# A change to a kernel

A Trainium2 kernel in raw Bass. Each change is traced through the code before it is run; then its result is given, and at the end why.

## The inputs

From the reference program:

~~~python
D_MODEL = 1024
BATCH = 1
SEQ = 1024
DEPTH = 1
N_MEM = 256
ML_HEADS = 4
ML_DIM = 1024
ML_HEAD_DIM = ML_DIM // ML_HEADS
ML_CHUNK = 128
HG_EXPAND = 128
HG_DIM = 1024
HG_HEADS = HG_DIM // HG_EXPAND
HG_VDIM = HG_DIM // HG_HEADS
HG_CHUNK = 64
X_HEADS = 4
X_HEAD_DIM = D_MODEL // X_HEADS
D_FF = 2816
CONV_W = 3
EPS = 1e-6
IN_SPLITS = (2 * ML_DIM, ML_DIM, ML_DIM, 4 * ML_HEADS,
             HG_DIM, HG_DIM, HG_DIM, HG_DIM, HG_DIM,
             D_MODEL, D_MODEL)
IN_DIM = 4 * ML_DIM + 4 * ML_HEADS + 5 * HG_DIM + 2 * D_MODEL
kernel_name = "hybrid_mlstm_hgrn2_gated_merge_encoder"
_drawn_inputs = setup_inputs
def setup_inputs(seed: int = 0) -> dict:
    key = jax.random.key(seed)
    ks = jax.random.split(key, 26)
    f32 = jnp.float32
    def nrm(k, shape, scale):
        return jax.random.normal(k, shape, f32) * scale
    def gain(k, shape):
        return 1.0 + 0.02 * jax.random.normal(k, shape, f32)
    fbias_mask = jnp.array([0.0, 1.0, 0.0, 1.0], f32)[:, None]
    ml_gate_b = (fbias_mask * jnp.linspace(3.0, 6.0, ML_HEADS, dtype=f32)[None, :])[None] \
        + nrm(ks[6], (DEPTH, 4, ML_HEADS), 0.1)
    return {
        "x": nrm(ks[0], (BATCH, SEQ, D_MODEL), 1.0),
        "mem": nrm(ks[1], (BATCH, N_MEM, D_MODEL), 1.0),
        "norm_mix_g": gain(ks[2], (DEPTH, D_MODEL)),
        "w_in": nrm(ks[3], (DEPTH, D_MODEL, IN_DIM), D_MODEL ** -0.5),
        "ml_conv_w": nrm(ks[4], (DEPTH, CONV_W, 2 * ML_DIM), CONV_W ** -0.5),
        "ml_conv_b": nrm(ks[5], (DEPTH, 2 * ML_DIM), 0.02),
        "ml_gate_b": ml_gate_b,
        "ml_norm_g": gain(ks[7], (DEPTH, ML_DIM)),
        "hg_lb": nrm(ks[8], (2, DEPTH + 1, HG_DIM), 0.1),
        "hg_norm_g": gain(ks[9], (DEPTH, HG_DIM)),
        "w_branch_m": nrm(ks[10], (DEPTH, ML_DIM, D_MODEL), ML_DIM ** -0.5),
        "w_branch_h": nrm(ks[11], (DEPTH, HG_DIM, D_MODEL), HG_DIM ** -0.5),
        "w_out": nrm(ks[12], (DEPTH, D_MODEL, D_MODEL), D_MODEL ** -0.5),
        "norm_x_g": gain(ks[13], (DEPTH, D_MODEL)),
        "norm_mem_g": gain(ks[14], (DEPTH, D_MODEL)),
        "w_q_x": nrm(ks[15], (DEPTH, D_MODEL, D_MODEL), D_MODEL ** -0.5),
        "w_kv_x": nrm(ks[16], (DEPTH, D_MODEL, 2 * D_MODEL), D_MODEL ** -0.5),
        "w_o_x": nrm(ks[17], (DEPTH, D_MODEL, D_MODEL), D_MODEL ** -0.5),
        "norm_ffn_g": gain(ks[18], (DEPTH, D_MODEL)),
        "w_up": nrm(ks[19], (DEPTH, D_MODEL, 2 * D_FF), D_MODEL ** -0.5),
        "ffn_conv_w": nrm(ks[20], (DEPTH, CONV_W, D_FF), CONV_W ** -0.5),
        "ffn_conv_b": nrm(ks[21], (DEPTH, D_FF), 0.02),
        "w_down": nrm(ks[22], (DEPTH, D_FF, D_MODEL), D_FF ** -0.5),
        "norm_final_g": gain(ks[23], (D_MODEL,)),
    }
def setup_inputs(seed=0):
    import zlib
    import numpy as np
    out = dict(_drawn_inputs(seed))
    spreads = {}
    factors = {'norm_mix_g': 3.933,
     'ml_conv_b': 64.0,
     'ml_norm_g': 21.671,
     'hg_lb': 8.0,
     'hg_norm_g': 8.0,
     'norm_x_g': 8.0,
     'norm_mem_g': 8.0,
     'norm_ffn_g': 14.424,
     'ffn_conv_b': 19.316,
     'norm_final_g': 8.441}
    for name, (base, spread) in spreads.items():
        noise = np.random.default_rng([zlib.crc32(name.encode()), seed]).standard_normal(out[name].shape)
        drawn = base * np.exp(spread * noise) if base else spread * noise
        out[name] = __import__('jax').numpy.asarray(drawn.astype(out[name].dtype))
    for name, factor in factors.items():
        out[name] = (out[name] * factor).astype(out[name].dtype)
    return out
~~~

## The kernel

This version passes the check below. Parts that the changes do not touch are left out, as marked.

~~~python
from contextlib import ExitStack
import concourse.bass as bass
from concourse import mybir
ALU = mybir.AluOpType
ACT = mybir.ActivationFunctionType
F32 = mybir.dt.float32
F32R = mybir.dt.float32r
U8 = mybir.dt.uint8
AX_X = mybir.AxisListType.X
P = 128
D = 1024
T = 1024
M = 256
KT = D // P
NT = T // P
HALF = T // 2
BC = 256
FF = 2816
EPS = 1e-6
ML_HEADS, HG_HEADS, X_HEADS = 4, 8, 4
XN = 6
LEVELS = 7
ROWS = 36
BWD = 32
GATE_COL = 4096
HG_T_COL, HG_N_COL, MERGE_COL = 4112, 7184, 9232
class Blk:
    def __init__(self, base, i=0, step=0):
        self.base, self.i, self.step = base, i, step
        self.slot = base % 2
    def ahead(self, k):
        return Blk(self.base + k, self.i, self.step)
    def count(self, k=0):
        return self.i * self.step + (self.base + 1 + k) if self.step else self.base + 1 + k
    def slot_dmas(self):
        c = 16 * (self.base // 2 + 1)
        return self.i * (8 * self.step) + c if self.step else c
    def unit(self, u, k=0):
        c = FIRST_UNITS + 4 * (self.base - k - KV - 1) + u + 1
        return self.i * (4 * self.step) + c if self.step else c
# ... lines 41 to 44 left out
B_ML = B_HGN + 8
B_GATE = B_ML + 16
B_BRANCH = B_GATE + 8
B_OUT = B_BRANCH + 8
B_Q = B_OUT + 4
# ... lines 50 to 53 left out
class Group:
# ... lines 55 to 66 left out
    def unit(self, half, u, offset=0):
        return self.times(8, FIRST_UNITS + 4 * (B_FF - KV - 1 + half) + 8 * offset + u + 1)
class Line:
    def __init__(self, eng, sem):
        self.eng, self.sem, self.n = eng, sem, 0
# ... lines 72 to 75 left out
    def free(self, ins):
        self.n += 1
        ins.then_inc(self.sem, 1)
    def restart(self):
        self.eng.sem_clear(self.sem)
        self.n = 0
def signal(eng, ins, sem, value):
    ins.then_inc(sem, 1)
    eng.wait_ge(sem, value)
def view(t, off, *dims):
    a = t[:]
# ... lines 87 to 92 stand in the diff
    x, mem = A["x"][0], A["mem"][0]
    w_in = A["w_in"][0].rearrange("(k p) n -> p k n", p=P)
    def wk(name):
        return A[name][0].rearrange("(k p) n -> p k n", p=P)
    with ExitStack() as ctx:
        def sb(name, shape, dt=F32, c=ctx):
            return c.enter_context(nc.sbuf_tensor(name, shape, dt))
        def sem(name):
            return ctx.enter_context(nc.semaphore(name))
# ... lines 102 to 104 left out
        rowsD = dram("decay_rows", [2, ROWS, T])
        hT = dram("hg_T", [3072, T])
        hN = dram("hg_N", [T, 2048])
        mT = dram("ml_T", [2048, T])
        mN = dram("ml_N", [T, 2048])
# ... lines 110 to 114 left out
        attT_d = dram("attended_T", [D, T])
        kxT_d = dram("mem_keys_T", [D, M])
        vx_d = dram("mem_values", [M, D])
        ident = sb("ident", [P, P])
# ... lines 119 to 127 stand in the diff
        lb_h = sb("lb_h", [P, 2, 2])
# ... lines 129 to 133 left out
        fcw = colT[:, 134:200].rearrange("p (w k) -> p w k", w=3)
# ... lines 135 to 141 stand in the diff
        negh = sb("negh", [P, 1])
# ... lines 143 to 145 left out
        gcol = sb("gcol", [P, 2])
# ... lines 147 to 149 left out
        ev = sb("ev", [P, 4, HALF])
# ... lines 151 to 158 left out
        with ExitStack() as c:
            nb = norm_bufs("_0", c)
            gi = sb("gi", [ROWS, T], F32, c)
# ... lines 162 to 164 left out
            gw = sb("gw", [ROWS, 3, T], F32, c)
            greset = sb("greset", [ROWS, T], F32, c)
# ... lines 167 to 171 left out
            lmask_f = sb("lmask_f", [P, LEVELS, P], F32, c)
        with ExitStack() as c:
# ... lines 174 to 183 left out
            cv = sb("cv", [P, T], F32, c)
# ... lines 185 to 207 stand in the diff
                b_raw = sb("b_raw", [P, KT, T], F32, c1)
# ... lines 209 to 228 left out
        ps = ctx.enter_context(nc.psum_tensor("ps", [P, 8, 512], F32))
        psw = ps[:, :, :].rearrange("p b n -> p (b n)")
        const_ld, param_ld, g2_ld, ones_done, col_tr, col_ready, col_done, w_ld0 = [
            sem(n) for n in ("const_ld", "param_ld", "g2_ld", "ones_done", "col_tr", "col_ready", "col_done", "w_ld0")]
        w_ld1, w_hi, w_lo, unit_done, ev_done, st0, st1, kv_st0 = [
            sem(n) for n in ("w_ld1", "w_hi", "w_lo", "unit_done", "ev_done", "st0", "st1", "kv_st0")]
        kv_st1, nld0, nld1, g_ld, n_sq, n_rs, n_mul, n_tr = [
            sem(n) for n in ("kv_st1", "nld0", "nld1", "g_ld", "n_sq", "n_rs", "n_mul", "n_tr")]
        n_hi, n_lo, grow_ld, grow_dve, grow_act, g_tr, rows_st, act_line = [
            sem(n) for n in ("n_hi", "n_lo", "grow_ld", "grow_dve", "grow_act", "g_tr", "rows_st", "act_line")]
        dve_line, pool_line, h_qld, h_vld, h_sig, h_init, h_lv, h_upd = [
            sem(n) for n in ("dve_line", "pool_line", "h_qld", "h_vld", "h_sig", "h_init", "h_lv", "h_upd")]
        h_updy, h_yc, h_pred, h_diag, h_kdt, h_kd, h_u, h_s = [
# ... lines 242 to 253 stand in the diff
            sem(n) for n in ("gt_ld1", "gt_sig", "br_done", "br_st0", "br_st1", "kx_ld", "a_sc", "a_mx")]
        a_exp, a_nrm, a_tr, a_pt, a_att, a_ev, a_st, acc_ld = [
# ... lines 256 to 263 stand in the diff
        b_ld = [sem("b_ld%d" % k) for k in range(KT)]
        x_ld = [sem("x_ld%d" % k) for k in range(4)]
        res_add = sem("res_add")
        w_ld, st, kv_st, nld = (w_ld0, w_ld1), (st0, st1), (kv_st0, kv_st1), (nld0, nld1)
        gt_ld, br_st = (gt_ld0, gt_ld1), (br_st0, br_st1)
        block = ctx.enter_context(nc.Block())
# ... lines 270 to 277 stand in the diff
                    sp.wait_ge(w_lo, b.count(-2))
                sp.dma_start(w4[:, b.slot], src).then_inc(w_ld[b.slot], 16)
            def stream(base, count, col):
                with sp.Fori(0, count // 2) as i:
# ... lines 282 to 285 left out
            for w, (name, t) in enumerate(NORM0):
# ... lines 287 to 293 left out
                src = mem if name == "mem" else x
# ... lines 295 to 335 left out
        def _(pool):
# ... lines 337 to 368 left out
            for d in range(2):
                pool.dma_start(gi[BWD * d:BWD * d + 4], gT[8 * d:8 * d + 4, :]).then_inc(grow_ld, 16)
# ... lines 371 to 377 stand in the diff
            pool.wait_ge(grow_act, 4)
            pool.wait_ge(g_tr, 1)
            def load_q(h):
                for k in range(3):
                    r = h * P + k * D if isinstance(h, int) else pool.snap(h * P + k * D)
                    pool.dma_start(qfb[:, k], hT[at(r, P), :]).then_inc(h_qld, 16)
            def load_v(h):
                for k in range(2):
                    c = h * P + k * D if isinstance(h, int) else pool.snap(h * P + k * D)
                    pool.dma_start(vg[:, k], hN[:, at(c, P)].rearrange("(c p) n -> p c n", p=P)).then_inc(h_vld, 16)
# ... lines 388 to 411 left out
            with pool.Fori(1, HG_HEADS - 1) as h:
                hg_pool(h, False)
# ... lines 414 to 456 stand in the diff
            ml_pool(ML_HEADS - 1, False, True)
            def operand_loads(dst, src, tiles, loaded):
                for k in tiles:
                    pool.dma_start(dst[:, k], src[k * P:(k + 1) * P, :]).then_inc(loaded[k], 16)
            def gate_loads(q):
                j, kind, c = q // 4, 1 - q // 2 % 2, q % 2
                r = kind * D + j * BC + c * P
                pool.dma_start(gt[:, q % 2], mgT[r:r + P, :]).then_inc(gt_ld[q % 2], 16)
            pool.wait_ge(unit_done, Blk(B_GATE + 7).unit(3))
# ... lines 466 to 504 left out
        def _(act):
# ... lines 506 to 515 left out
            def unit_out(b, u):
                act.wait_ge(unit_done, b.unit(u))
                signal(act, act.activation(ev[:, u], ps[:, u], ACT.Copy), ev_done, b.unit(u))
# ... lines 519 to 616 left out
            def hg_act(h, step, last=False):
# ... lines 618 to 678 left out
                act.dma_start(yT_d[at(row, P), :], Yc[:]).then_inc(h_st, 16)
# ... lines 680 to 685 left out
            hg_act(0, 0)
# ... lines 687 to 693 stand in the diff
                rowy = act.snap(j * BC) if step else 0
                def gate_unit(k):
                    blk, u = b[k // 4], k % 4
# ... lines 697 to 703 stand in the diff
                def squares(s):
                    act.wait_ge(m_hm, j * NT + s + 1)
                    for d, c in ((0, s), (1, NT - 1 - s)):
                        ins = act.activation(sq[:, d], Hm[:, c], ACT.Square, accum_out=ss[:, 1, c:c + 1])
                        if d and s == NT - 1:
                            signal(act, ins, m_ss, j + 1)
                        elif d:
# ... lines 711 to 762 stand in the diff
                    act.wait_ge(b_ld[k], 16)
                else:
                    act.wait_ge(a_ld[k], 16 * max(o // KT, 1))
                signal(act, act.activation(hi[:, k], loaded[:, k], ACT.Copy), op_hi, o + 1)
# ... lines 767 to 889 left out
        def _(dve):
# ... lines 891 to 894 left out
            def norm_mul(w, bufs):
# ... lines 896 to 900 left out
                src = bufs["xt"][:, w % 2] if w < 10 else acc[:, (w - 10) % NT]
                slot, first = (w % 2, 0) if w < 10 else ((w - 10) % NT % XN, 10 + (w - 10) // NT * NT)
# ... lines 903 to 912 left out
            for w, (name, t) in enumerate(NORM0):
# ... lines 914 to 917 left out
                    split_lo(Blk(1))
# ... lines 919 to 925 stand in the diff
            signal(dve, dve.tensor_tensor(lb_raw[:, :, 1], lb_raw[:, :, 0], lb_raw[:, :, 1], ALU.subtract), col_done, 1)
# ... lines 927 to 1071 left out
                split_lo(Blk(B_HGN + j + 1))
            hg_dve(0, 0)
# ... lines 1074 to 1136 stand in the diff
                    ins = dve.scalar_tensor_tensor(Hm[:, c], Hm[:, c], rstd[:, 1, c:c + 1], mo[:, c], ALU.mult, ALU.mult)
                    if c < NT - 1:
# ... lines 1139 to 1145 stand in the diff
            ml_dve(ML_HEADS - 1, 2, True)
            def operand_lo(o, hi, lo, loaded):
# ... lines 1148 to 1263 left out
        def _(pe):
# ... lines 1265 to 1270 left out
            def half_T(b, u, part, op):
                c, t = u // 2, u % 2
                if part == 0:
                    wait_bank(b, u)
                    if u == 0:
                        pe.wait_ge(w_lo, b.count())
                ks = range(4 * part, 4 * part + 4)
                for k in ks:
                    for q, (sw, mw) in enumerate(((0, 0), (0, 1), (1, 0))):
                        ins = pe.matmul(ps[:, u], W[sw][:, b.slot, k, c * P:(c + 1) * P], op[mw][:, k, t * HALF:(t + 1) * HALF],
                                        start=k == 0 and q == 0, stop=k == KT - 1 and q == 2)
                if part:
                    ins.then_inc(unit_done, 1)
# ... lines 1284 to 1314 left out
            opA, opB = (a_hi, a_lo), (b_hi, b_lo)
            def norm_tr(w, bufs):
# ... lines 1317 to 1320 left out
                slot = w % 2 if w < 10 else (w - 10) % NT % XN
# ... lines 1322 to 1328 stand in the diff
                    pe.wait_ge(col_ready, 1)
                pe.wait_ge(w_lo, n + 1)
                if n >= 2:
                    pe.wait_ge(ev_done, n - 1)
# ... lines 1333 to 1353 left out
            for u in range(2):
# ... lines 1355 to 1358 left out
                ins.then_inc(unit_done, 1)
            for k in range(4):
                if k == 3:
                    pe.wait_ge(grow_dve, 3)
                    for q in range(3):
# ... lines 1364 to 1370 stand in the diff
                for j in range(2):
                    whole(half_T, Blk(B_HGT + j, i, 2), opA)
            with pe.Fori(0, 4) as i:
                for j in range(2):
                    whole(half_N, Blk(B_HGN + j, i, 2), opA)
            def hg_pe(h, step):
# ... lines 1377 to 1379 left out
                fill = iter([(half_T, bT, u, p) for u in range(4) for p in range(2)] + [(half_N, bN, u, p) for u in range(4) for p in range(2)])
                def dense(n=1):
                    for _ in range(n):
                        f, b, u, p = next(fill)
                        f(b, u, p, opA)
# ... lines 1385 to 1433 left out
                pe.wait_ge(h_y, h + 1)
                for c in range(NT):
                    ins = pe.transpose(pair(1, c), chunk(qs, c), ident[:])
                ins.then_inc(h_yt, 1)
                dense()
# ... lines 1439 to 1517 stand in the diff
                whole(half_T, Blk(B_BRANCH + n), opB if n % 2 else opA)
# ... lines 1519 to 1525 left out
            for j in range(X_HEADS):
# ... lines 1527 to 1532 left out
                fill = iter([(Blk(B_Q + j + 1), u, p) for u in range(4) for p in range(2)] if j + 1 < X_HEADS else [])
                def dense():
                    for f in fill:
                        half_T(*f, opA)
                        break
# ... lines 1538 to 1626 left out
    onehot = np.zeros((ROWS, ML_HEADS), np.float32)
    sel8 = np.zeros((ROWS, 8), np.float32)
    for j in range(ML_HEADS):
        onehot[j, j] = onehot[BWD + j, j] = 1.0
        sel8[j, j] = sel8[BWD + j, ML_HEADS + j] = 1.0
    dirsel = np.zeros((ROWS, 2, P), np.float32)
# ... lines 1633 to 1648 left out
~~~

## The check

Each version is built for the chip and then run in the instruction-level simulator with its race detector on. The run must end, and the outputs must be finite and agree with the reference within bounds. A version can fail by a data race, a semaphore race, a deadlock, NaN or inf, wrong values, a read of memory that it has not written, or a refusal by the build. The simulator fills memory that was never written with NaN and refuses most reads of bytes that still belong to an earlier tile.

## Change 1, to the kernel above

~~~diff
--- before.py
+++ after.py
@@ -87,6 +87,10 @@
     return bass.AP(a.tensor, off, [list(a.ap[0])] + [list(d) for d in dims])
 def at(i, n):
     return slice(i, i + n) if isinstance(i, int) else bass.ds(i, n)
+def half_view(t, h, n=T):
+    return view(t, h * n // 2, [n + n // 2 - h * n, 2], [1, n // 2])
+def half_chunks(t, h):
+    return view(t, h * HALF, [T + HALF - h * T, 2], [P, NT // 2], [1, P])
 def level_tot(l):
     return sum(2 * (T >> k) for k in range(1, l))
 def build(nc, A, out):
@@ -119,9 +123,7 @@
         lmask = sb("lmask", [P, LEVELS, P], U8)
         cmask = sb("cmask", [P, 2, P])
         ones = sb("ones", [P, P])
-        onehot = sb("onehot", [ROWS, ML_HEADS])
         sel8 = sb("sel8", [ROWS, 8])
-        dirsel = sb("dirsel", [ROWS, 2, P])
         gate_bias = sb("gate_bias", [ROWS, 2])
         lb = sb("lb", [P, 2, HG_HEADS])
         lb_rest = sb("lb_rest", [P, 2, HG_HEADS])
@@ -135,7 +137,8 @@
         cw = sb("cw", [P, 2, 4])
         cols = sb("cols", [P, 3, NT, 2, ML_HEADS])
         decb = sb("decb", [P, NT, 2, ML_HEADS])
-        hcol = sb("hcol", [P, 3, NT, 2])
+        hcol = sb("hcol", [P, 2, NT, 2])
+        icol = sb("icol", [P, 2, NT])
         hdec = sb("hdec", [P, NT, 2])
         ss = sb("ss", [P, 2, 8])
         rstd = sb("rstd", [P, 2, 8])
@@ -185,23 +188,19 @@
             cs = sb("cs", [P, T], F32, c)
             gv = cs[:].rearrange("p (c v) -> p c v", c=NT)
         with ExitStack() as c:
-            rows = sb("rows", [ROWS, 2, T], F32, c)
-            rsel = sb("rsel", [ROWS, 2, T], F32, c)
-            mo = sb("mo", [P, NT, BC], F32, c)
-            mv = sb("mv", [P, NT, BC], F32, c)
-            kw = sb("kw", [P, 2, BC], F32, c)
-            Dm = sb("Dm", [P, 2, P], F32, c)
             mq = sb("mq", [P, 2, T], F32, c)
             mk = sb("mk", [P, 2, T], F32, c)
+            Em = sb("Em", [P, 2, T], F32, c)
+            wrow = sb("wrow", [P, 2, T], F32, c)
+            mv = sb("mv", [P, NT, BC + 1], F32, c)
             kN = sb("kN", [P, NT, BC], F32, c)
+            mo = sb("mo", [P, NT, BC], F32, c)
             Hm = sb("Hm", [P, NT, BC], F32, c)
+            kw = sb("kw", [P, 2, 2, BC], F32, c)
+            qw = sb("qw", [P, 2, 2, 2, P], F32, c)
             C = sb("C", [P, 2, 2, BC + 1], F32, c)
-            inter = sb("inter", [P, 2, BC], F32, c)
-            num = sb("num", [P, 2, BC], F32, c)
             sq = sb("sq", [P, 2, BC], F32, c)
-            Em = sb("Em", [P, 2, P], F32, c)
-            Pm = sb("Pm", [P, 2, P], F32, c)
-            den = sb("den", [P, 4, 2], F32, c)
+            den = sb("den", [P, 2, 2], F32, c)
         with ExitStack() as c:
             b_hi = sb("b_hi", [P, KT, T], F32R, c)
             with ExitStack() as c1:
@@ -242,12 +241,14 @@
             sem(n) for n in ("h_updy", "h_yc", "h_pred", "h_diag", "h_kdt", "h_kd", "h_u", "h_s")]
         h_o, h_ss, h_sq, h_rs, h_gate, h_silu, h_y, h_yt = [
             sem(n) for n in ("h_o", "h_ss", "h_sq", "h_rs", "h_gate", "h_silu", "h_y", "h_yt")]
-        h_ytc, h_st, conv_rd, conv_sig, conv_st, m_rows_ld, m_kt, m_kn = [
-            sem(n) for n in ("h_ytc", "h_st", "conv_rd", "conv_sig", "conv_st", "m_rows_ld", "m_kt", "m_kn")]
-        m_sel, m_sc, m_arg, m_exp, m_p, m_kw, m_int, m_icp = [
-            sem(n) for n in ("m_sel", "m_sc", "m_arg", "m_exp", "m_p", "m_kw", "m_int", "m_icp")]
-        m_upf, m_cf, m_in, m_hm, m_upb, m_cb, m_ss, m_rs = [
-            sem(n) for n in ("m_upf", "m_cf", "m_in", "m_hm", "m_upb", "m_cb", "m_ss", "m_rs")]
+        h_ytc, h_st, conv_rd, conv_sig, conv_st, m_kt, m_kn, m_sel = [
+            sem(n) for n in ("h_ytc", "h_st", "conv_rd", "conv_sig", "conv_st", "m_kt", "m_kn", "m_sel")]
+        m_sc, m_arg, m_exp, m_p, m_kw, m_qw, m_in, m_hm = [
+            sem(n) for n in ("m_sc", "m_arg", "m_exp", "m_p", "m_kw", "m_qw", "m_in", "m_hm")]
+        m_uf, m_ub, m_c, m_ss, m_rs, m_q_ld, m_k_ld, m_one = [
+            sem(n) for n in ("m_uf", "m_ub", "m_c", "m_ss", "m_rs", "m_q_ld", "m_k_ld", "m_one")]
+        m_e_ld = [sem("m_e_ld%d" % k) for k in range(2)]
+        m_w_ld = [sem("m_w_ld%d" % k) for k in range(2)]
         m_og, m_y, m_yt, m_ytc, m_st, op_hi, op_lo, gt_ld0 = [
             sem(n) for n in ("m_og", "m_y", "m_yt", "m_ytc", "m_st", "op_hi", "op_lo", "gt_ld0")]
         gt_ld1, gt_sig, br_done, br_st0, br_st1, kx_ld, a_sc, a_mx = [
@@ -256,8 +257,8 @@
             sem(n) for n in ("a_exp", "a_nrm", "a_tr", "a_pt", "a_att", "a_ev", "a_st", "acc_ld")]
         f_conv, f_gelu, f_mul, f_hi, f_lo, f_dn, f_acc, fin_sq = [
             sem(n) for n in ("f_conv", "f_gelu", "f_mul", "f_hi", "f_lo", "f_dn", "f_acc", "fin_sq")]
-        fin_rs, fin_mul, fin_st, h_sgate, h_q, h_keys, h_ksum, m_qk_ld = [
-            sem(n) for n in ("fin_rs", "fin_mul", "fin_st", "h_sgate", "h_q", "h_keys", "h_ksum", "m_qk_ld")]
+        fin_rs, fin_mul, fin_st, h_sgate, h_q, h_keys, h_ksum = [
+            sem(n) for n in ("fin_rs", "fin_mul", "fin_st", "h_sgate", "h_q", "h_keys", "h_ksum")]
         m_v_ld, m_o_ld = [
             sem(n) for n in ("m_v_ld", "m_o_ld")]
         a_ld = [sem("a_ld%d" % k) for k in range(KT)]
@@ -270,8 +271,8 @@
         NORM0 = [("mem", t) for t in range(2)] + [("x", t) for t in (2, 3, 4, 5, 6, 7, 0, 1)]
         @block.sync
         def _(sp):
-            for t, name in ((ident, "c_ident"), (lmask_f, "c_lmask"), (cmask, "c_cmask"), (onehot, "c_onehot"),
-                            (sel8, "c_sel8"), (dirsel, "c_dirsel"), (greset, "c_reset")):
+            for t, name in ((ident, "c_ident"), (lmask_f, "c_lmask"), (cmask, "c_cmask"),
+                            (sel8, "c_sel8"), (greset, "c_reset")):
                 sp.dma_start(t[:], A[name]).then_inc(const_ld, 16)
             def weights(b, src):
                 if b.step or b.base >= 2:
@@ -371,7 +372,8 @@
                 pool.dma_start(gf[BWD * d:BWD * d + 4], gT[8 * d + 4:8 * d + 8, :]).then_inc(grow_ld, 16)
             pool.wait_ge(grow_dve, 2)
             pool.dma_start(rowsD[0], gbc[:]).then_inc(rows_st, 16)
-            pool.dma_start(rowsD[1], gi[:]).then_inc(rows_st, 16)
+            pool.wait_ge(grow_act, 2)
+            pool.dma_start(rowsD[1], gw[:, 0]).then_inc(rows_st, 16)
             pool.wait_ge(st[0], 16 * 13)
             pool.wait_ge(st[1], 16 * 12)
             pool.wait_ge(rows_st, 32)
@@ -414,43 +416,74 @@
             hg_pool(HG_HEADS - 1, True)
             def ml_cols(j, k):
                 return at(j * BC + k * D if isinstance(j, int) else pool.snap(j * BC + k * D), BC)
-            def load_qk(j):
-                for k, t in enumerate((mq, mk)):
-                    pool.dma_start(t[:], mT[ml_cols(j, k), :].rearrange("(k p) t -> p k t", p=P)).then_inc(m_qk_ld, 16)
+            def load_q(j):
+                pool.dma_start(mq[:], mT[ml_cols(j, 0), :].rearrange("(k p) t -> p k t", p=P)).then_inc(m_q_ld, 16)
+            def load_k(j):
+                pool.dma_start(mk[:], mT[ml_cols(j, 1), :].rearrange("(k p) t -> p k t", p=P)).then_inc(m_k_ld, 16)
+            def load_mv(j):
+                pool.dma_start(mv[:, :, 0:BC], mN[:, ml_cols(j, 0)].rearrange("(c p) n -> p c n", p=P)).then_inc(m_v_ld, 16)
+            def load_rows(dst, kind, j, h, loaded):
+                for d in range(2):
+                    r = BWD * d + j if isinstance(j, int) else pool.snap(j + BWD * d)
+                    o = HALF * (d ^ h)
+                    pool.dma_start(dst[:, d, o:o + HALF], rowsD[kind, at(r, 1), o:o + HALF].to_broadcast([P, HALF])).then_inc(loaded, 16)
             pool.wait_ge(conv_st, 256)
             pool.wait_ge(h_y, HG_HEADS)
-            load_qk(0)
+            load_k(0)
+            load_q(0)
+            pool.wait_ge(h_st, 128)
+            for h in range(2):
+                load_rows(Em, 0, 0, h, m_e_ld[h])
+            for h in range(2):
+                load_rows(wrow, 1, 0, h, m_w_ld[h])
+            signal(pool, pool.memset(mv[:, :, BC:BC + 1], 1.0), m_one, 1)
             pool.wait_ge(st[0], 16 * 29)
             pool.wait_ge(st[1], 16 * 28)
-            pool.wait_ge(h_st, 128)
-            pool.dma_start(rows[:, 0], rowsD[0]).then_inc(m_rows_ld, 16)
-            pool.dma_start(rows[:, 1], rowsD[1]).then_inc(m_rows_ld, 16)
-            def load_mv(j):
-                pool.dma_start(mv[:], mN[:, ml_cols(j, 0)].rearrange("(c p) n -> p c n", p=P)).then_inc(m_v_ld, 16)
+            load_mv(0)
             def ml_pool(j, first, last=False):
                 line.restart()
                 pool.wait_ge(m_kn, j + 1)
                 pool.wait_ge(m_sel, j + 1)
                 for s in range(NT):
+                    jump = NT - 1 - 2 * s
                     if s:
-                        pool.wait_ge(m_upb, j * NT + s)
-                    jump = NT - 1 - 2 * s
-                    pool.tensor_tensor(kw[:], view(kN, s * BC, [jump * BC, 2], [1, BC]),
-                                       view(hcol, 4 * NT + 2 * s, [2 * jump + 1, 2], [0, BC]), ALU.mult).then_inc(m_kw, 1)
+                        if s == 1:
+                            pool.wait_ge(m_q_ld, j * 16 + 16)
+                        if s in (1, NT // 2):
+                            pool.wait_ge(m_w_ld[s // 4], j * 32 + 32)
+                        if s >= 3:
+                            pool.wait_ge(m_in, j * NT + s - 1)
+                        pool.tensor_tensor(view(qw, s % 2 * 4 * P, [2 * P, 2], [P, 2], [1, P]),
+                                           view(mq, s * P, [jump * P, 2], [T, 2], [1, P]),
+                                           view(wrow, s * P, [T + jump * P, 2], [0, 2], [1, P]), ALU.mult).then_inc(m_qw, 1)
+                    if s < NT - 1:
+                        if s >= 2:
+                            pool.wait_ge(m_ub, j * (NT - 1) + s - 1)
+                        pool.tensor_tensor(kw[:, s % 2], view(kN, s * BC, [jump * BC, 2], [1, BC]),
+                                           view(hcol, 2 * NT + 2 * s, [2 * jump + 1, 2], [0, BC]), ALU.mult).then_inc(m_kw, 1)
                     if s == 0:
                         if not first:
                             pool.wait_ge(m_st, j * 16)
                         pool.dma_start(mo[:], mN[:, ml_cols(j, 1)].rearrange("(c p) n -> p c n", p=P)).then_inc(m_o_ld, 16)
+                        if not last:
+                            pool.wait_ge(m_sc, j + 1)
+                            load_k(j + 1)
+                    if s == NT // 2 and not last:
+                        pool.wait_ge(m_in, j * NT + NT // 2)
+                        load_rows(Em, 0, j + 1, 0, m_e_ld[0])
+                        pool.wait_ge(m_qw, j * (NT - 1) + NT // 2 - 1)
+                        load_rows(wrow, 1, j + 1, 0, m_w_ld[0])
                 if not last:
-                    pool.wait_ge(m_int, j * NT + NT)
-                    load_qk(j + 1)
-                    pool.wait_ge(m_upb, j * NT + NT)
+                    pool.wait_ge(m_qw, j * (NT - 1) + NT - 1)
+                    load_q(j + 1)
+                    load_rows(wrow, 1, j + 1, 1, m_w_ld[1])
+                    pool.wait_ge(m_in, j * NT + NT)
+                    load_rows(Em, 0, j + 1, 1, m_e_ld[1])
                     load_mv(j + 1)
                 pool.wait_ge(m_ss, j + 1)
                 line(pool.tensor_tensor(rstd[:, 1], ss[:, 1], per_ml[:].to_broadcast([P, 8]), ALU.mult))
                 line(pool.tensor_tensor(rstd[:, 1], rstd[:, 1], eps_col[:].to_broadcast([P, 8]), ALU.add))
                 signal(pool, pool.tensor_tensor(rstd[:, 1], rstd[:, 1], negh[:].to_broadcast([P, 8]), ALU.pow), m_rs, j + 1)
-            load_mv(0)
             ml_pool(0, True)
             with pool.Fori(1, ML_HEADS - 1) as j:
                 ml_pool(j, False)
@@ -687,7 +720,14 @@
             with act.Fori(1, HG_HEADS - 1) as h:
                 hg_act(h, 2)
             hg_act(HG_HEADS - 1, 2, True)
-            def ml_act(j, step):
+            def token_keys(j):
+                act.wait_ge(m_kt, j + 1)
+                signal(act, act.activation(kN[:].rearrange("p c k -> p (c k)"), psw[:, 2048:4096], ACT.Copy,
+                                           scale=BC ** -0.5), m_kn, j + 1)
+            def decay_exp(j, h):
+                act.wait_ge(m_arg, j * 2 + h + 1)
+                signal(act, act.activation(half_view(Em, h), half_view(Em, h), ACT.Exp), m_exp, j * 2 + h + 1)
+            def ml_act(j, step, last=False):
                 line.restart()
                 b = [Blk(B_GATE, j, step), Blk(B_GATE + 1, j, step)]
                 rowg = [[act.snap(j * (2 * BC) + k * BC + c * P) if step else k * BC + c * P for c in range(2)] for k in range(2)]
@@ -697,7 +737,8 @@
                     c = u // 2
                     if u % 2 == 0:
                         act.wait_ge(st[c], j * 32 + 16 * (29 - c + k // 4))
-                    unit_out(blk, u)
+                    act.wait_ge(unit_done, blk.unit(u))
+                    signal(act, act.activation(ev[:, u], ps[:, u % 2], ACT.Copy), ev_done, blk.unit(u))
                     if u % 2:
                         act.dma_start(mgT[at(rowg[k // 4][c], P), :].rearrange("p (u n) -> p u n", u=2),
                                       ev[:, 2 * c:2 * c + 2]).then_inc(st[c], 16)
@@ -711,52 +752,42 @@
                             line(ins)
                         else:
                             line.free(ins)
-                if not step:
-                    act.wait_ge(h_st, 128)
-                act.wait_ge(m_kt, j + 1)
-                signal(act, act.activation(kN[:].rearrange("p c k -> p (c k)"), psw[:, 2048:4096], ACT.Copy,
-                                           scale=BC ** -0.5), m_kn, j + 1)
-                act.wait_ge(m_sel, j + 1)
-                for s in range(NT):
-                    g = j * NT + s
-                    act.wait_ge(m_arg, g + 1)
-                    if s:
-                        act.wait_ge(m_p, g)
-                    signal(act, act.activation(Em[:], Dm[:], ACT.Exp), m_exp, g + 1)
-                    act.wait_ge(m_int, g + 1)
-                    if s:
-                        act.wait_ge(m_hm, g)
-                    for d, c in ((0, s), (1, NT - 1 - s)):
-                        ins = act.activation(inter[:, d], ps[:, 5, d * BC:(d + 1) * BC], ACT.Copy, scale=hcol[:, 0, c, d:d + 1])
-                        if d:
-                            signal(act, ins, m_icp, g + 1)
-                        else:
-                            line.free(ins)
+                for s in range(NT - 1):
                     if s == 1:
                         split_hi(b[1])
-                    if s not in (3, 7):
-                        gate_unit(s if s < 3 else s - 1)
                     if s == 5:
                         split_hi(b[1].ahead(1))
                     if s > NT // 2:
                         squares(s - 1)
-                act.wait_ge(m_o_ld, j * 16 + 16)
-                signal(act, act.activation(mo[:], mo[:], ACT.Sigmoid), m_og, j + 1)
+                    gate_unit(s)
+                    if s == 3:
+                        act.wait_ge(m_o_ld, j * 16 + 16)
+                        signal(act, act.activation(mo[:], mo[:], ACT.Sigmoid), m_og, j + 1)
+                    if s == NT // 2 and not last:
+                        decay_exp(j + 1, 0)
+                squares(NT - 2)
                 squares(NT - 1)
-                gate_unit(6)
+                if not last:
+                    token_keys(j + 1)
+                    decay_exp(j + 1, 1)
+                gate_unit(7)
                 act.wait_ge(m_yt, j + 1)
                 staged = mo[:].rearrange("p c n -> p (c n)").rearrange("p (k t) -> p k t", k=2)
                 for k in range(2):
-                    ins = act.activation(staged[:, k], psw[:, 2048 + k * D:2048 + (k + 1) * D], ACT.Copy, scale=gcol[:, k:k + 1])
+                    o = (2 + 4 * k) * 512
+                    ins = act.activation(staged[:, k], psw[:, o:o + D], ACT.Copy, scale=gcol[:, k:k + 1])
                     if k:
                         signal(act, ins, m_ytc, j + 1)
                     else:
                         line.free(ins)
                 act.dma_start(yT_d[at(rowy, BC), :].rearrange("(k p) t -> p k t", p=P), staged).then_inc(m_st, 16)
-                gate_unit(7)
+            for h in range(2):
+                decay_exp(0, h)
+            token_keys(0)
             ml_act(0, 0)
-            with act.Fori(1, ML_HEADS) as j:
+            with act.Fori(1, ML_HEADS - 1) as j:
                 ml_act(j, 2)
+            ml_act(ML_HEADS - 1, 2, True)
             def operand_hi(o, hi, loaded):
                 k = o % KT
                 if o // KT == 1:
@@ -919,7 +950,7 @@
                 if w >= 2:
                     split_lo(Blk(w))
                 norm_lo(w, t, a_hi, a_lo)
-            dve.wait_ge(const_ld, 112)
+            dve.wait_ge(const_ld, 80)
             dve.wait_ge(param_ld, 144)
             line(dve.tensor_copy(lmask[:], lmask_f[:]))
             dve.wait_ge(col_ready, 1)
@@ -1074,63 +1105,75 @@
             with dve.Fori(1, HG_HEADS - 1) as h:
                 hg_dve(h, 2)
             hg_dve(HG_HEADS - 1, 2, True)
-            dve.wait_ge(m_rows_ld, 32)
-            def ml_start(j):
-                line.free(dve.tensor_copy(hcol[:], cols[:, :, :, :, at(j, 1)].rearrange("p q c d o -> p q c (d o)")))
-                line.free(dve.tensor_copy(hdec[:], decb[:, :, :, at(j, 1)].rearrange("p c d o -> p c (d o)")))
-                line.free(dve.memset(C[:], 0.0))
-                signal(dve, dve.tensor_scalar(rsel[:], rows[:], onehot[:, at(j, 1)], None, ALU.mult), m_sel, j + 1)
+            def head_cols(j):
+                line.free(dve.tensor_copy(hcol[:], cols[:, 0:2, :, :, at(j, 1)].rearrange("p q c d o -> p q c (d o)")))
+                signal(dve, dve.tensor_copy(hdec[:], decb[:, :, :, at(j, 1)].rearrange("p c d o -> p c (d o)")), m_sel, j + 1)
+            def input_cols(j):
+                line(dve.tensor_copy(icol[:].rearrange("p d c -> p c d"), cols[:, 2, :, :, at(j, 1)].rearrange("p c d o -> p c (d o)")))
+            def decay_args(j, h):
+                dve.wait_ge(m_e_ld[h], j * 32 + 32)
+                line(dve.tensor_tensor(half_chunks(Em, h), half_chunks(Em, h),
+                                       view(icol, h * NT // 2, [NT + NT // 2 - h * NT, 2], [1, NT // 2], [0, P]), ALU.add))
+                signal(dve, dve.tensor_tensor(half_chunks(Em, h), half_chunks(Em, h),
+                                              view(cmask, 0, [P, 2], [0, NT // 2], [1, P]), ALU.min), m_arg, j * 2 + h + 1)
+            def decayed_scores(j, h):
+                if h == 0:
+                    dve.wait_ge(m_sc, j + 1)
+                dve.wait_ge(m_exp, j * 2 + h + 1)
+                signal(dve, dve.scalar_tensor_tensor(half_view(Em, h), view(ps, 2048 + h * 512, [512 - h * 1024, 2], [1, 512]), BC ** -0.5,
+                                                     half_view(Em, h), ALU.mult, ALU.mult), m_p, j * 2 + h + 1)
             def ml_dve(j, step, last=False):
                 line.restart()
                 b = [Blk(B_GATE, j, step), Blk(B_GATE + 1, j, step)]
+                decayed_scores(j, 0)
+                if not step:
+                    decayed_scores(j, 1)
+                else:
+                    decay_args(j, 1)
+                    decayed_scores(j, 1)
                 for s in range(NT):
                     g = j * NT + s
                     cf, cb = s, NT - 1 - s
-                    dve.wait_ge(m_sc, g + 1)
-                    if s:
-                        dve.wait_ge(m_exp, g)
-                    signal(dve, dve.scalar_tensor_tensor(Dm[:].rearrange("p d t -> p (d t)"), ps[:, 4, 2 * P:4 * P], 0.0,
-                                                         cmask[:].rearrange("p d t -> p (d t)"), ALU.min, ALU.add), m_arg, g + 1)
-                    dve.wait_ge(m_exp, g + 1)
-                    if s:
-                        dve.wait_ge(m_in, g)
-                    signal(dve, dve.scalar_tensor_tensor(Pm[:].rearrange("p d t -> p (d t)"), ps[:, 4, 0:2 * P], BC ** -0.5,
-                                                         Em[:].rearrange("p d t -> p (d t)"), ALU.mult, ALU.mult), m_p, g + 1)
+                    step_c = 2 * (cb - cf) + 1
                     dve.wait_ge(m_in, g + 1)
-                    step_c = 2 * (cb - cf) + 1
-                    line(dve.tensor_tensor(den[:, 0], ps[:, 6, 0:2], view(hcol, 2 * cf, [step_c, 2]), ALU.mult))
-                    line.free(dve.tensor_tensor(den[:, 1], den[:, 0], ps[:, 6, 2:4], ALU.add))
-                    for d, c in ((0, cf), (1, cb)):
-                        line.free(dve.scalar_tensor_tensor(C[:, d, :, BC:BC + 1], C[:, d, :, BC:BC + 1], hdec[:, c, d:d + 1],
-                                                           ps[:, 6, 4 + 2 * d:6 + 2 * d].rearrange("p (k n) -> p k n", k=2), ALU.mult, ALU.add))
-                    for d, c, done, sg in ((0, cf, m_upf, m_cf), (1, cb, m_upb, m_cb)):
-                        dve.wait_ge(done, g + 1)
-                        signal(dve, dve.scalar_tensor_tensor(C[:, d, :, 0:BC], C[:, d, :, 0:BC], hdec[:, c, d:d + 1],
-                                                             ps[:, 4 + d].rearrange("p (k n) -> p k n", k=2), ALU.mult, ALU.add), sg, g + 1)
-                    line(dve.scalar_tensor_tensor(den[:, 2], den[:, 1], -1.0, den[:, 1], ALU.mult, ALU.max))
-                    line(dve.tensor_tensor(den[:, 0], den[:, 2], view(hcol, 2 * NT + 2 * cf, [step_c, 2]), ALU.max))
-                    line(dve.reciprocal(den[:, 3], den[:, 0]))
-                    dve.wait_ge(m_icp, g + 1)
-                    line(dve.tensor_tensor(num[:].rearrange("p d n -> p (d n)"), inter[:].rearrange("p d n -> p (d n)"), ps[:, 7], ALU.add))
+                    raw_den = view(ps, 2 * 512 + BC, [512, 2])
+                    line(dve.scalar_tensor_tensor(den[:, 0], raw_den, -1.0, raw_den, ALU.mult, ALU.max))
+                    line(dve.tensor_tensor(den[:, 0], den[:, 0], view(hcol, 2 * cf, [step_c, 2]), ALU.max))
+                    line(dve.reciprocal(den[:, 1], den[:, 0]))
                     for d, c in ((0, cf), (1, cb)):
                         if s < NT // 2:
-                            ins = dve.tensor_scalar(Hm[:, c], num[:, d], den[:, 3, d:d + 1], None, ALU.mult)
+                            ins = dve.tensor_scalar(Hm[:, c], ps[:, 2 + d, 0:BC], den[:, 1, d:d + 1], None, ALU.mult)
                         else:
-                            ins = dve.scalar_tensor_tensor(Hm[:, c], num[:, d], den[:, 3, d:d + 1], Hm[:, c], ALU.mult, ALU.add)
+                            ins = dve.scalar_tensor_tensor(Hm[:, c], ps[:, 2 + d, 0:BC], den[:, 1, d:d + 1], Hm[:, c], ALU.mult, ALU.add)
                         if d:
                             signal(dve, ins, m_hm, g + 1)
                         else:
                             line.free(ins)
+                    if s < NT - 1:
+                        for d, c, done in ((0, cf, m_uf), (1, cb, m_ub)):
+                            dve.wait_ge(done, j * (NT - 1) + s + 1)
+                            u = ps[:, 4 + 2 * d:6 + 2 * d, 0:BC + 1]
+                            if s:
+                                ins = dve.scalar_tensor_tensor(C[:, d], C[:, d], hdec[:, c, d:d + 1], u, ALU.mult, ALU.add)
+                            else:
+                                ins = dve.tensor_copy(C[:, d], u)
+                            if d:
+                                signal(dve, ins, m_c, j * (NT - 1) + s + 1)
+                            else:
+                                line.free(ins)
                     if s == 1:
                         split_lo(b[1])
                         if step:
                             dve.wait_ge(m_ytc, j)
                         f2 = dve.snap(j * 2) if step else 0
                         line(dve.tensor_copy(gcol[:], ml_g[:, at(f2, 2)]))
+                    if s == NT // 2 and not last:
+                        input_cols(j + 1)
+                        decay_args(j + 1, 0)
                     if s == 5:
                         split_lo(b[1].ahead(1))
                 if not last:
-                    ml_start(j + 1)
+                    head_cols(j + 1)
                 dve.wait_ge(m_og, j + 1)
                 dve.wait_ge(m_rs, j + 1)
                 for c in range(NT):
@@ -1139,7 +1182,10 @@
                         line.free(ins)
                     else:
                         signal(dve, ins, m_y, j + 1)
-            ml_start(0)
+            head_cols(0)
+            input_cols(0)
+            for h in range(2):
+                decay_args(0, h)
             ml_dve(0, 0)
             with dve.Fori(1, ML_HEADS - 1) as j:
                 ml_dve(j, 2)
@@ -1322,7 +1368,7 @@
                 for k in range(KT):
                     ins = pe.transpose(psw[:, b0 + k * P:b0 + (k + 1) * P], bufs["xn"][:, slot, k * P:(k + 1) * P], ident[:])
                 ins.then_inc(n_tr, 1)
-            pe.wait_ge(const_ld, 112)
+            pe.wait_ge(const_ld, 80)
             def kv(n):
                 if n == 0:
                     pe.wait_ge(n_lo, 2)
@@ -1364,7 +1410,8 @@
                         for c in range(NT):
                             i = q * NT + c
                             o = (4 + i // 12) * 512 + (i % 12) * ROWS
-                            pe.transpose(psw[:, o:o + ROWS], gw[:, q, c * P:(c + 1) * P], ident[0:ROWS, 0:ROWS])
+                            src = gw[:, 1 + q] if q < 2 else gi
+                            pe.transpose(psw[:, o:o + ROWS], src[:, c * P:(c + 1) * P], ident[0:ROWS, 0:ROWS])
                     pe.matmul(ps[:, 6, 0:64], ones[0:ROWS, :], gds[:].rearrange("p c h -> p (c h)"), start=True, stop=True).then_inc(g_tr, 1)
                 whole(half_T, Blk(B_HGT + k), opA)
             with pe.Fori(2, 6) as i:
@@ -1439,79 +1486,87 @@
             hg_pe(0, 0)
             with pe.Fori(1, HG_HEADS) as h:
                 hg_pe(h, 2)
-            def ml_pe(j, step):
-                b = [Blk(B_GATE, j, step), Blk(B_GATE + 1, j, step)]
-                fill = iter([(b[k], u, p) for k in range(2) for u in range(4) for p in range(2)])
-                def dense(n=1):
-                    for _ in range(n):
-                        half_T(*next(fill), opA)
-                pe.wait_ge(m_qk_ld, j * 32 + 32)
-                if step:
-                    pe.wait_ge(m_ytc, j)
-                else:
-                    pe.wait_ge(h_ytc, HG_HEADS)
-                    pe.wait_ge(h_y, HG_HEADS)
+            def ml_scores(j):
+                pe.wait_ge(m_q_ld, j * 16 + 16)
+                pe.wait_ge(m_kn, j + 1)
+                for c in range(NT):
+                    o = 2048 + c * P
+                    for k in range(2):
+                        ins = pe.matmul(psw[:, o:o + P], mk[:, k, c * P:(c + 1) * P], mq[:, k, c * P:(c + 1) * P], start=k == 0, stop=k == 1)
+                ins.then_inc(m_sc, 1)
+            def ml_keys(j):
+                pe.wait_ge(m_k_ld, j * 16 + 16)
                 for c in range(NT):
                     for k in range(2):
                         o = 2048 + c * BC + k * P
                         ins = pe.transpose(psw[:, o:o + P], mk[:, k, c * P:(c + 1) * P], ident[:])
                 ins.then_inc(m_kt, 1)
-                dense()
+            def ml_pe(j, step, last=False):
+                b = [Blk(B_GATE, j, step), Blk(B_GATE + 1, j, step)]
+                fill = iter([(b[k], u, p) for k in range(2) for u in range(4) for p in range(2)])
+                def dense():
+                    b_, u, part = next(fill)
+                    c, t = u // 2, u % 2
+                    if part == 0:
+                        pe.wait_ge(ev_done, b_.unit(u - 2))
+                        if u == 0:
+                            pe.wait_ge(w_lo, b_.count())
+                    for k in range(4 * part, 4 * part + 4):
+                        for q, (sw, mw) in enumerate(((0, 0), (0, 1), (1, 0))):
+                            ins = pe.matmul(ps[:, u % 2], W[sw][:, b_.slot, k, c * P:(c + 1) * P], opA[mw][:, k, t * HALF:(t + 1) * HALF],
+                                            start=k == 0 and q == 0, stop=k == KT - 1 and q == 2)
+                    if part:
+                        ins.then_inc(unit_done, 1)
                 pe.wait_ge(m_v_ld, j * 16 + 16)
                 for s in range(NT):
-                    g = j * NT + s
-                    cs_ = (s, NT - 1 - s)
-                    tok = lambda t, k, c: t[:, k, c * P:(c + 1) * P]
-                    if s == 0:
-                        pe.wait_ge(m_kn, j + 1)
-                        pe.wait_ge(m_sel, j + 1)
-                    else:
-                        pe.wait_ge(m_cb, g)
-                    for d, c in enumerate(cs_):
-                        for k in range(2):
-                            pe.matmul(ps[:, 4, d * P:(d + 1) * P], tok(mk, k, c), tok(mq, k, c), start=k == 0, stop=k == 1)
-                    for d, c in enumerate(cs_):
-                        o = (2 + d) * P
-                        pe.matmul(ps[:, 4, o:o + P], dirsel[:, d], rsel[:, 0, c * P:(c + 1) * P], start=True, stop=False)
-                        ins = pe.matmul(ps[:, 4, o:o + P], rsel[:, 1, c * P:(c + 1) * P], dirsel[:, d], start=False, stop=True)
-                    ins.then_inc(m_sc, 1)
-                    for d, c in enumerate(cs_):
-                        for k in range(2):
-                            pe.matmul(ps[:, 5, d * BC:(d + 1) * BC], tok(mq, k, c), C[:, d, k, 0:BC], start=k == 0, stop=k == 1)
-                        for k in range(2):
-                            ins = pe.matmul(ps[:, 6, d:d + 1], tok(mq, k, c), C[:, d, k, BC:BC + 1], start=k == 0, stop=k == 1)
-                    ins.then_inc(m_int, 1)
+                    g, u7 = j * NT + s, j * (NT - 1) + s
+                    if s:
+                        pe.wait_ge(m_qw, u7)
+                        pe.wait_ge(m_c, u7)
+                        pe.wait_ge(m_hm, g)
+                        for d in range(2):
+                            for k in range(2):
+                                pe.matmul(ps[:, 2 + d, 0:BC + 1], qw[:, s % 2, d, k], C[:, d, k], start=k == 0, stop=False)
+                    elif step:
+                        pe.wait_ge(m_ytc, j)
+                    if s in (0, NT // 2):
+                        pe.wait_ge(m_p, j * 2 + s // 4 + 1)
+                    for d, c in ((0, s), (1, NT - 1 - s)):
+                        ins = pe.matmul(ps[:, 2 + d, 0:BC + 1], Em[:, d, c * P:(c + 1) * P], mv[:, c], start=s == 0, stop=True)
+                    ins.then_inc(m_in, 1)
                     dense()
-                    pe.wait_ge(m_kw, g + 1)
-                    for d in range(2):
-                        for k in range(2):
-                            pe.matmul(ps[:, 6, 4 + 2 * d + k:5 + 2 * d + k], kw[:, d, k * P:(k + 1) * P], ones[:, 0:1], start=True, stop=True)
-                    pe.wait_ge(m_p, g + 1)
-                    if s:
-                        pe.wait_ge(m_hm, g)
-                    for d, c in enumerate(cs_):
-                        pe.matmul(ps[:, 7, d * BC:(d + 1) * BC], Pm[:, d], mv[:, c], start=True, stop=True)
-                        ins = pe.matmul(ps[:, 6, 2 + d:3 + d], Pm[:, d], ones[:, 0:1], start=True, stop=True)
-                    ins.then_inc(m_in, 1)
-                    for d, c, done in ((0, cs_[0], m_upf), (1, cs_[1], m_upb)):
-                        if d:
-                            pe.wait_ge(m_icp, g + 1)
-                        for k in range(2):
-                            ins = pe.matmul(ps[:, 4 + d, k * BC:(k + 1) * BC], kw[:, d, k * P:(k + 1) * P], mv[:, c], start=True, stop=True)
-                        ins.then_inc(done, 1)
-                    if s % 2 == 0:
+                    if s < NT - 1:
+                        pe.wait_ge(m_kw, u7 + 1)
+                        if s == 0:
+                            pe.wait_ge(m_p, j * 2 + 2)
+                        for d, c, done in ((0, s, m_uf), (1, NT - 1 - s, m_ub)):
+                            for k in range(2):
+                                ins = pe.matmul(ps[:, 4 + 2 * d + k, 0:BC + 1], kw[:, s % 2, d, k * P:(k + 1) * P], mv[:, c], start=True, stop=True)
+                            ins.then_inc(done, 1)
                         dense()
-                dense(2)
+                if not last:
+                    ml_keys(j + 1)
+                dense()
+                if not last:
+                    ml_scores(j + 1)
                 pe.wait_ge(m_y, j + 1)
                 for k in range(2):
                     for c in range(NT):
-                        o = 2048 + k * D + c * P
+                        o = (2 + 4 * k) * 512 + c * P
                         ins = pe.transpose(psw[:, o:o + P], Hm[:, c, k * P:(k + 1) * P], ident[:])
                 ins.then_inc(m_yt, 1)
-                dense()
+            pe.wait_ge(h_ytc, HG_HEADS)
+            pe.wait_ge(h_y, HG_HEADS)
+            ml_keys(0)
+            ml_scores(0)
+            pe.wait_ge(ev_done, Blk(B_GATE).unit(-1))
+            pe.wait_ge(m_one, 1)
             ml_pe(0, 0)
-            with pe.Fori(1, ML_HEADS) as j:
+            with pe.Fori(1, ML_HEADS - 1) as j:
                 ml_pe(j, 2)
+            ml_pe(ML_HEADS - 1, 2, True)
+            pe.wait_ge(ev_done, Blk(B_BRANCH).unit(-1))
+            pe.wait_ge(m_ytc, ML_HEADS)
             first_T(Blk(B_BRANCH), opA, 0)
             first_T(Blk(B_BRANCH + 1), opB, KT)
             for n in range(2, 8):
~~~

### Trace

**Step 1. The diff in order.**
- `half_view`, `half_chunks`: per direction `d`, one half of `[P, 2, T]`, halves swapped between directions.
- Constants: `onehot`, `dirsel` dropped; `const_ld` 112 becomes 80. `hcol` has 2 kinds; `icol` is new.
- mLSTM scope: `Em`, `wrow` become `[P,2,T]`, `mv` gets a column, `kw` and `qw` are double-buffered; `rows`, `rsel`, `Dm`, `Pm`, `inter`, `num` go.
- Semaphores: `m_q_ld`, `m_k_ld`, `m_e_ld[2]`, `m_w_ld[2]`, `m_qw`, `m_uf`, `m_ub`, `m_c`, `m_one`.
- Pool: `rowsD[1]` from `gw[:, 0]`; new loads and `qw` products.
- Act: `token_keys`, `decay_exp`; gate units evacuated from banks 0 and 1.
- DVE: `decay_args`, `decayed_scores`; denominator, `Hm` and `C` straight from PSUM.
- PE: column transposes from `gw[:,1]`, `gw[:,2]`, `gi`; scores in banks 4–5, keys in 4–7, numerators in 2–3, updates in 4–7, y transposes in 2, 3, 6, 7.

**Step 2. Constants and space.** Five constant DMAs give 5 × 16 = 80, as awaited. The old scope held eight 8 KiB tiles plus about 15 KiB. The new one has eight, with `mv` at 8224 bytes, plus `kw` 4096, `qw` 4096, `C` 4112, `sq` 2048 and `den` 16. It is smaller.

**Step 3. Are the column kinds renumbered consistently?** Formerly `hcol` 0 scaled `inter`, 1 was the floor, 2 weighted the keys. Now transposes give 0 = `gw[:,1]` (floor), 1 = `gw[:,2]` (keys), 2 = `gi`. DVE takes the floor at `view(hcol, 2 * cf, ...)`, pool the weight at `2 * NT + 2 * s`, and `input_cols` takes `cols[:, 2`. `wrow` carries `gw[:,0]`, the former inter scale. All agree. Which write of `gw[:,0]` the count `grow_act` 2 covers is in lines left out.

**Step 4. Are the half views right?** h=0: offset 0, stride 1024+512 = 1536, so d=1 begins at its second half. h=1: offset 512, stride 512, so d=1 begins at 1024, its first half. The PSUM view for h=1 starts at 2560 with stride −512, so d=1 reads bank 4, chunks 0–3. `load_rows` uses `HALF * (d ^ h)`, the same split. Steps s=0..3 touch d0 chunks 0–3 and d1 chunks 7–4, hence h=0. `icol` strides are 12 and −4 + 8 = 4 for d, also right.

**Step 5. Decay values.** The old `min(x, 0) + cmask` becomes `min(x, cmask)`. For a mask of 0 or a very negative number, both exponentiate alike; the constant itself is not printed.

**Step 6. Does pool overwrite live operands?** `qw[s%2]` at s=3 waits `m_in` ≥ 8j+2, so PE step 1 has finished. `kw[s%2]` at s=2 waits `m_ub` ≥ 7j+1. At a head change, `m_in` ≥ 8j+8 covers both. `Em` half 0 is reloaded after 8j+4, half 1 after 8j+8; `wrow` half 0 after `m_qw` 7j+3, covering s=1..3. `mk` reloads after `m_sc` j+1, `mq` after both `m_sc` and `m_qw`. Each two-DMA half waits for the full 32 per head, which agrees with the Trainium skill's DMA page that only full counts mean landed data.

**Step 7. PSUM banks.** At s=0 update matmuls overwrite the scores in 4–5 only after `m_p` 2j+2, and yT in 6–7 after `m_ytc` j. At s≥1 they wait `m_c` 7j+s. Numerators in 2–3 wait `m_hm` 8j+s. `ml_keys(j+1)` follows the s=7 wait `m_c` 7j+7. `ml_scores(j+1)` waits `m_kn`, so `kN` has been evacuated before banks 4–5 are reused. Gate unit u waits for unit u−2, matching `u % 2`. On the first head the wait on `unit(-1)` frees banks 2 and 3. No pair stands unordered.

**Step 8. Gate counts and deadlock.** `dense` runs 8 + 7 + 1 = 16 times against 16 entries. At head end, act needs `m_kt` from `ml_keys(j+1)`, then `m_arg` 2(j+1)+2. DVE gives that after `m_sc` j+2, which PE raises after `m_kn`, given by act before that `m_arg` wait. The last `dense` is part 1 and has no wait. The s=7 `dense` waits unit 5, which act evacuated at its s=5. DVE's `m_y` needs `m_rs`, hence `squares(7)`, which precedes `token_keys`. No cycle appears. In mid-head, DVE at s=4 waits `m_e_ld[0]`, whose load needs only `m_in` 8j+4 and `m_qw` 7j+3, both already met.

**Step 9. First loads over the earlier scope.** `mk` and `mq` now sit in the first 16 KiB of their scope and load after `h_y` = 8 without `h_st`. PE still transposes `qs` after `h_y`. Where `qs` and `Yc` lie is in lines left out, so this remains a risk. `Em`, `wrow` and `mv` wait `h_st` 128, and act's dropped `h_st` wait is covered through `m_e_ld` → `m_arg`.

**Step 10. Is each new VectorE operand legal?** `decayed_scores` takes one tensor from PSUM and `Em` from SBUF. The `C` update takes `C` from SBUF and `u` from PSUM. The late `Hm` update takes one from each. The denominator differs:
`raw_den = view(ps, 2 * 512 + BC, [512, 2])`
`dve.scalar_tensor_tensor(den[:, 0], raw_den, -1.0, raw_den, ALU.mult, ALU.max)`
Both tensor inputs are PSUM, banks 2 and 3, column 256. The old line took `den[:, 1]` twice, an SBUF tile. The Trainium skill's PSUM page states that a VectorE instruction may take at most one tensor input from PSUM, and that with two the second reads as zeros with no error. These are tensor inputs, not pointer scalars, and no exempt pair applies.

**Step 11. What would follow on the chip?** The intended value is max(−x, x) = |x|. With the second input zero it is max(−x, 0). For a head with x = 5 and floor 0.1, the denominator becomes 0.1 instead of 5. Positive sums would be wrong at step 0 already. A builder check on operands would stop the kernel before it runs; whether one exists is not printed.

**Step 12. Weighing.** The two-PSUM denominator is present on every schedule and is met at build time if operand rules are checked. If the rule is only modelled, it yields wrong values; if neither, the version could pass. The unseen overlap in step 9 ranks below it. The forecast is a refusal by the build over the two PSUM inputs, with wrong values next.

Verdict before the run: the build refuses it (chance of passing: 32 in 100).

### Result

The version was refused by the build.

~~~text
AssertionError: scalar_tensor_tensor: in0 and in1 cannot both be in PSUM; an instruction reads at most one non-scalar input from PSUM (copy one to SBUF first)
  line 1701, in kernel: build(nc, aps, out)
  line 920, in build: @block.vector
  line 1189, in _: ml_dve(0, 0)
  line 1140, in ml_dve: line(dve.scalar_tensor_tensor(den[:, 0], raw_den, -1.0, raw_den, ALU.mult, ALU.max))
~~~

## Trying a fix

Step 10 of the trace found this fault: in0 and in1 of the refused scalar_tensor_tensor are both raw_den, column 256 of banks 2 and 3. A repair must leave one PSUM input per instruction; the floor from hcol can pair with each pass.

~~~diff
--- before.py
+++ after.py
@@ -1138,6 +1138,6 @@
                     dve.wait_ge(m_in, g + 1)
                     raw_den = view(ps, 2 * 512 + BC, [512, 2])
-                    line(dve.scalar_tensor_tensor(den[:, 0], raw_den, -1.0, raw_den, ALU.mult, ALU.max))
-                    line(dve.tensor_tensor(den[:, 0], den[:, 0], view(hcol, 2 * cf, [step_c, 2]), ALU.max))
+                    line(dve.scalar_tensor_tensor(den[:, 0], raw_den, -1.0, view(hcol, 2 * cf, [step_c, 2]), ALU.mult, ALU.max))
+                    line(dve.tensor_tensor(den[:, 0], den[:, 0], raw_den, ALU.max))
                     line(dve.reciprocal(den[:, 1], den[:, 0]))
                     for d, c in ((0, cf), (1, cb)):
~~~

The first line gives max(-x, floor) and the second max of that and x, which equals max(|x|, floor), each with one PSUM input. Instruction count, line counts and space are unchanged, and m_hm still follows both PSUM reads. The first pass now reads hcol, whose copy precedes the awaited m_sel signal. The PE block had not been built when the message came, and the early mk and mq loads of step 9 may still race with the earlier scope, so a hidden second fault is the main risk. Chance of passing: 64 in 100.

The patched version passed the check.

The run confirms that the refusal is gone and that the check found no race or wrong value behind it; the patched version was not run on a chip. The patch cures the fault and gives up nothing of the change. "The floor from `hcol` can pair with each pass" is inexact: the patched second pass pairs `raw_den` with `den[:, 0]`, which already carries the floor. No other printed VectorE line takes two PSUM tensors.

## Why change 1 failed

The Trainium skill's PSUM page gives the rule that decides the case: a VectorE instruction may take at most one tensor input from PSUM. The kernel before the change formed the absolute value from `den[:, 1]` twice. That tile is in SBUF, which kept the same form legal.

The trace in hindsight. Step 10 decided it: it set the two `raw_den` operands against the one-PSUM-input rule.

Step 8 is false where it says the load "needs only `m_in` 8j+4 and `m_qw` 7j+3". The `m_qw` wait stands after `load_rows(Em, 0, j + 1, 0, m_e_ld[0])`, and earlier in pool's order that load also follows `m_w_ld[1]` at 32j+32 and `m_ub` at 7j+3.

Step 11 is too wide where it says "Positive sums would be wrong": with the second input zero, a positive sum at or below the floor still gives the floor, which is the intended value.

The message settles step 12's doubt whether the build checks operands.

Step 3 left the `gw[:, 0]` count, step 5 the mask constant and step 9 the place of `qs` to unprinted lines. The patched version keeps all three unchanged, so the step 9 overlap is not a fault the check found there.

To carry over. When a change makes a VectorE instruction read matmul results directly from PSUM, count its tensor inputs in PSUM, and count one view passed as both in0 and in1 as two.
